# A change to a kernel

A Trainium2 kernel in raw Bass. Each change is traced through the code before it is run; then its result is given, and at the end why.

## The inputs

From the reference program:

~~~python
D_MODEL = 1024
BATCH = 1
SEQ = 256
DEPTH = 2
N_MEM = 256
N_MIXERS = 2
D_MIX = D_MODEL
XA_HEADS = 4
XA_HEAD_DIM = D_MODEL // 16
D_XA = XA_HEADS * XA_HEAD_DIM
D_TOK = D_MIX - D_XA
CONV_WIDTH = 3
ML_HEADS = 4
ML_HEAD_DIM = D_TOK // ML_HEADS
ML_CHUNK = 64
QK_CONV_WIDTH = 4
D_FF = 256 * int(math.ceil(8 * D_MODEL / 3 / 256))
LN_EPS = 1e-5
DEEPNORM_ALPHA = (2.0 * DEPTH) ** 0.25
DEEPNORM_BETA = (8.0 * DEPTH) ** -0.25
N_CONV_LAYERS = (DEPTH + 1) // 2
N_MLSTM_LAYERS = DEPTH // 2
D_IN_CONV = 3 * D_TOK + D_XA
D_IN_MLSTM = 4 * D_TOK + 2 * ML_HEADS + D_XA
DEPTH_2 = 1
CHUNK = 64
MAX_STREAM_CHUNKS = 64
POOL_WINDOWS = (2, 4, 8, 16)
POOL_GROUPS = len(POOL_WINDOWS)
D_POOL = D_MODEL // 2
POOL_GW = D_POOL // POOL_GROUPS
D_CONV = D_MODEL // 2
CONV_WIDTH_2 = 31
N_HEADS = 8
QK_NOPE = 64
QK_ROPE = 32
V_HEAD = 64
Q_LORA = 384
KV_LORA = 256
ROPE_THETA = 10000.0
Q_BLOCK = 128
N_BRANCH = 3
OFF_CONV = D_POOL
OFF_Q = OFF_CONV + 2 * D_CONV
N_EXPERTS = 16
def setup_inputs(seed=0):
    out = dict(first_inputs(seed))
    for name, value in second_inputs(seed + 1).items():
        if name != "x":
            out[name + "_2"] = value
    return out
def setup_inputs(seed=0):
    import zlib
    import numpy as np
    out = dict(_drawn_inputs(seed))
    spreads = {}
    factors = {'head_norm_g': 4.162,
     'b_gate_2': 2.727,
     'conv_b_2': 3.393,
     'conv_ln_g_2': 3.398,
     'conv_ln_b_2': 8.0,
     'q_norm_g_2': 8.0,
     'kv_norm_g_2': 4.369,
     'ln2_b_2': 2.796,
     'pool_scale_2': 5.841}
    for name, (base, spread) in spreads.items():
        noise = np.random.default_rng([zlib.crc32(name.encode()), seed]).standard_normal(out[name].shape)
        drawn = base * np.exp(spread * noise) if base else spread * noise
        out[name] = jnp.asarray(drawn.astype(out[name].dtype))
    for name, factor in factors.items():
        out[name] = (out[name] * factor).astype(out[name].dtype)
    return out
~~~

## The kernel

This version passes the check below. Parts that the changes do not touch are left out, as marked.

~~~python
import collections
import math
from contextlib import ExitStack
import numpy as np
import concourse.bass as bass
from concourse import mybir
from concourse.alu_op_type import AluOpType as ALU
D = 1024
T = 256
FF = 2816
NEXP = 16
NG = 4
# ... lines 13 to 22 left out
    def ffn(gate, up, down, gi, ui, di, chunks, up0, late=None):
# ... lines 24 to 33 left out
    def rows(name, idx, blocks, n0, n1, step=2):
# ... lines 35 to 38 left out
            tiles.append(("w_out", (l,), k, k + 2, 0, D))
# ... lines 40 to 102 left out
POFF = {}
# ... lines 104 to 109 left out
NR, NS, LOOK, OPEN = 4, 4, 2, 0
# ... lines 111 to 113 left out
    def __init__(self, sem, step=1):
        self.sem, self.step, self.value, self.after, self.dry = sem, step, 0, {}, True
    def up(self, *events):
        self.value += self.step
        for event in events:
            self.after[event] = self.value
        return self.sem, self.step
    def at(self, *event):
        return self.sem, self.after.get(event, self.step) if self.dry else self.after[event]
# ... lines 123 to 125 left out
        self.after[event] = self.value
# ... lines 127 to 132 left out
    def wait_ge(self, sem, value):
        if self.met.get(id(sem), 0) < value:
            self.e.wait_ge(sem, value)
            self.met[id(sem)] = value
# ... lines 137 to 150 left out
    def tile(self, look=LOOK):
        self.upto(self.taken + look)
        self.taken += 1
    def ahead(self, look=LOOK):
        self.upto(self.taken + look - 1)
    def rows(self, ntile, hook={}, tail=False, opened=False):
# ... lines 157 to 178 left out
    def __init__(self, ar, at=0):
        self.ar, self.at = ar, at
# ... lines 181 to 184 left out
def program(nc, A, out):
# ... lines 186 to 189 left out
    with ctx:
# ... lines 191 to 201 left out
        mhi = sb("mhi", [128, 8, T], f32r)
        mlo = sb("mlo", [128, 8, T], f32r)
        hf = sb("hf", [128, 2, 2, T])
        hhi = sb("hhi", [128, 2, 2, T], f32r)
        hlo = sb("hlo", [128, 2, 2, T], f32r)
# ... lines 207 to 224 left out
        def P(name, a=0, b=None):
            lo, hi = POFF[name]
            return par[:, lo + a:(hi if b is None else lo + b)]
# ... lines 228 to 255 left out
        place = {}
# ... lines 257 to 286 left out
        sel = arena.take(512)[0:4].rearrange("p (h n) -> p h n", h=4)
        gs = arena.take(5 * T).rearrange("p (s n) -> p s n", s=5)[0:4]
        g_li, g_z, g_e, g_AA, g_em = [gs[:, i, :] for i in range(5)]
        ac = arena.take(16).rearrange("p (t n) -> p t n", t=2)
        wt = arena.take(4 * 384).rearrange("p (h n) -> p h n", h=4)
# ... lines 292 to 299 left out
        den = arena.take(16).rearrange("p (s h t) -> p s h t", s=2, h=4)
# ... lines 301 to 308 left out
        cq = arena.take(2 * 384).rearrange("p (t n) -> p t n", t=2)
        ck = arena.take(2 * 288).rearrange("p (t n) -> p t n", t=2)
# ... lines 311 to 335 left out
        S = [up_wsum[:, 0:384], up_wsum[:, 384:768], tmp.rearrange("p s n -> p (s n)")[:, 0:384]]
# ... lines 337 to 347 left out
        earlier = arena.take(128)
# ... lines 349 to 367 left out
        tok_hi, tok_lo = [z[:, :, :].rearrange("p b n -> p (b n)").rearrange("p (t d) -> p t d", t=2) for z in (mhi, mlo)]
        hT_first = [blocks(flat3(z[:, 0, :, :]), 128) for z in (hhi, hlo)]
        hT_last = [z[:, 0:4, 0:128] for z in (xhi, xlo)]
        y_last = [flat3(z[:, 0, :, :]) for z in (hhi, hlo)]
# ... lines 372 to 382 left out
            w, n = tile_width(t), t[5] - t[4]
            return blocks(whi[i % NS][:, 0:w], n), blocks(wlo[i % NS][:, 0:w], n)
        def part_cols(i, n):
# ... lines 386 to 391 stand in the diff
        def tensor(e):
            need = Need(e)
            st = {"tile": 0, "bank": 0}
            holder = {}
            def mm(o, l, rr, start, stop):
                return e.matmul(o, l, rr, start=start, stop=stop)
            def tr(o, i, n):
                return e.transpose(o, i, ident[0:n, 0:n])
            class Tile:
                def __init__(self, name, n0=None, made=wlo_made):
                    self.i = i = st["tile"]
                    t = tiles[i]
                    assert t[0] == name and (n0 is None or t[4] == n0), (t, name, n0)
                    st["tile"] += 1
                    self.kb, self.k0, self.n, self.made, self.cuts = t[3] - t[2], t[2], t[5] - t[4], made, part_cuts(t)
                    self.hi, self.lo = tile_views(i)
                def wait(self, k):
# ... lines 409 to 411 left out
            def claim(b, *key):
                if b in holder:
                    need.wait_ge(*emptied(holder[b]))
                holder[b] = key
                place[key] = bank_t[b]
                return bank_t[b]
            def bank(*key):
                st["bank"] += 1
                return claim((st["bank"] - 1) % 4, *key)
            def x_rows(n, t=None):
                def wait(k):
                    for t_ in range(2) if t is None else [t]:
                        need.wait_ge(*dve.at("xT", n, k // 4, t_))
                return wait
            def cols(o, w, c0, m, hi, lo, wait):
                for k in range(w.kb):
                    w.wait(k)
                    wait(k)
# ... lines 430 to 434 left out
            def pair(key, w, hi, lo, wait, m=128):
                b = bank(*key)
                for j in range(w.n // m):
                    ins = cols(b[0:m, 256 * j:256 * j + 256], w, m * j, m, hi, lo, wait)
                ins.then_inc(*pe.up(("bank", key), w.used()))
            def parted(key, w, wait):
                for j in range(2):
                    b = bank(*key, j)
                    for k in range(w.kb):
                        w.wait(k)
                        wait(k)
                        wh, wl = w.hi[:, k, 128 * j:128 * j + 128], w.lo[:, k, 128 * j:128 * j + 128]
# ... lines 447 to 450 left out
                            mm(b[:, 256:512], wl, xhi[:, k, :], False, False)
                    ins.then_inc(*pe.up(("bank", (*key, j)), *([w.used()] if j else [])))
# ... lines 453 to 459 stand in the diff
                        wait(k0 + k)
                        lh, ll = hi[:, k0 + k, 128 * t:128 * t + 128], lo[:, k0 + k, 128 * t:128 * t + 128]
                        st_, en = start and k == 0, stop and k == w.kb - 1
                        for o, c0, c1 in outs:
                            mm(o, lh, w.hi[:, k, c0:c1], st_, False)
                        for o, c0, c1 in outs:
                            mm(o, lh, w.lo[:, k, c0:c1], False, False)
                        for o, c0, c1 in outs:
# ... lines 468 to 487 stand in the diff
            def open_take():
                return [Tile("ffn_w_gate"), Tile("ffn_w_up")]
            def open_half(f, ws, t, wait, amid=()):
                b = bank("open", f, t)
                for i, w in enumerate(ws):
                    done = ([("bank", ("open", f, t))] if i else []) + ([w.used()] if t else [])
                    rows_of(w, t, xhi, xlo, 0, [(b[:, 256 * i:256 * i + 256], 0, 256)], True, True, wait, [done] if done else (),
                            amid if i else ())
            def open_turn(f):
# ... lines 497 to 499 left out
                for ff in range(2):
                    for t in range(2):
                        ins = tr(b[:, 256 * ff + 128 * t:256 * ff + 128 * t + 128], hf[:, 0, t, 128 * ff:128 * ff + 128], 128)
                ins.then_inc(*pe.up(("bank", ("openT", f))))
            def ffn(f, n, opened=None):
                pend, y = [], []
                wait_x = x_rows(n)
                def outs(t):
                    return [(y[2 * t + i][:, :], 512 * i, 512 * i + 512) for i in range(2)]
                def down(w, t, c, done=()):
                    s = c % 2
                    rows_of(w, t, hhi[:, s, :, :], hlo[:, s, :, :], 0, outs(t), c == 0, c == CHUNKS - 1,
                            lambda k: need.wait_ge(*dve.at("hlo", f, c)), done)
                for c in range(CHUNKS):
                    if opened and c == 0:
                        open_half(f, opened, 1, wait_x)
# ... lines 516 to 531 left out
            def turn_x(n, t, q):
# ... lines 533 to 537 left out
                ins.then_inc(*pe.up(("bank", ("turn", n, t, q)), ("turned", n, t)))
# ... lines 539 to 541 left out
            def turning(n, t, *at):
                return [(at[q], lambda q=q: turn_x(n, t, q)) for q in range(2)]
# ... lines 544 to 561 left out
            def turn(l, h):
                b = bank("probT", l, h)
                need.wait_ge(*act.at("prob", l, h))
                for m in range(2):
                    for t in range(2):
                        ins = tr(b[:, 256 * m + 128 * t:256 * m + 128 * t + 128], mem_of[l].pbuf[:, h, t, 128 * m:128 * m + 128], 128)
                ins.then_inc(*pe.up(("bank", ("probT", l, h))))
            def value(l, h):
                o = claim(4, "mixed", l) if h == 0 else place["mixed", l]
                p2 = mem_of[l].pT[h % 2]
                need.wait_ge(*act.at("probT", l, h))
                for t in range(2):
                    for m in range(2):
                        c = 256 * t + 64 * h
                        ins = mm(o[:, c:c + 64], p2[:, m, 128 * t:128 * t + 128], vm[:, l, m, 64 * h:64 * h + 64], m == 0, m == 1)
                ins.then_inc(*pe.up(("value", l, h)))
            def finish(l):
                b = bank("mixedT", l)
                need.wait_ge(*dve.at("empty", ("mixed", l)))
                for k in range(2):
                    for t in range(2):
                        ins = tr(b[:, 256 * k + 128 * t:256 * k + 128 * t + 128], ob_m[:, t, 128 * k:128 * k + 128], 128)
                ins.then_inc(*pe.up(("bank", ("mixedT", l))))
            def mix_ready(l):
                return lambda j, k: need.wait_ge(*dve.at("mix", l, j))
            def conv_mixer():
                pair(("q", 0), Tile("w_in_conv", 2304), xhi, xlo, x_rows(1))
                steps = [lambda: (score(0, 0), score(0, 1)), lambda: (score(0, 2), score(0, 3)), lambda: turn(0, 0),
                         lambda: (value(0, 0), turn(0, 1)), lambda: (value(0, 1), turn(0, 2)), lambda: (value(0, 2), turn(0, 3)),
                         lambda: value(0, 3), lambda: finish(0), lambda: None]
                for j in range(3):
                    for i, part in enumerate((1, 2, 0)):
                        pair(("conv", part, j), Tile("w_in_conv", 768 * part + 256 * j), xhi, xlo, x_rows(1))
                        steps.pop(0)()
            def mlstm_mixer():
# ... lines 597 to 601 left out
                def decay_columns():
                    b = bank("decays")
                    need.wait_ge(*dve.at("AA"))
                    need.wait_ge(*act.at("em"))
                    for t in range(2):
# ... lines 607 to 617 stand in the diff
                    b = bank("attend", h)
                    for part in range(2):
                        need.wait_ge(*act.at("qk", (192 * h + 191) // 256, part))
                    at = [(qk[r0 // 256 % 2], r0 // 128 % 2, r0 % 128, (r1 - 1) % 128 + 1) for r0, r1 in rows]
                    for f, ((q_, k_), blk, p0, p1) in enumerate(at):
                        mm(b[:, 0:256], k_[p0:p1, blk, 0:128], q_[p0:p1, blk, :], f == 0, f == 1)
                    for f, ((q_, k_), blk, p0, p1) in enumerate(at):
                        ins = mm(b[:, 256:384], k_[p0:p1, blk, 128:256], q_[p0:p1, blk, 128:256], f == 0, f == 1)
                    ins.then_inc(*pe.up(("bank", ("attend", h))))
                def states(h):
                    b = bank("states", h)
                    s_ = sc[h % 2]
                    need.wait_ge(*dve.at("sc", h))
                    need.wait_ge(*act.at("va"))
                    need.wait_ge(*pool.at("one"))
                    mm(b[:, 0:193], s_[:, 0:128], va_l[:, 0, h, 0:193], True, True)
                    mm(b[:, 256:449], s_[:, 128:256], va_l[:, 0, h, 0:193], True, False)
                    ins = mm(b[:, 256:449], s_[:, 256:384], va_l[:, 1, h, 0:193], False, True)
                    ins.then_inc(*pe.up(("bank", ("states", h))))
# ... lines 637 to 645 stand in the diff
                        steps.pop(0)()
                big_rows("o", "w_in_mlstm", 4, xhi, xlo, lambda j, k: x_rows(4)(k), splits, 2304,
                         {0: lambda: (attend(2), attend(3)), 1: lambda: (states(2), states(3))})
            def mlstm_turned():
                for q in range(3):
# ... lines 651 to 654 left out
                    for k in range(2):
                        for t in range(2):
                            ins = tr(b[:, 256 * k + 128 * t:256 * k + 128 * t + 128], hv[t][:, 128 * (2 * q + k):128 * (2 * q + k) + 128], 128)
# ... lines 658 to 661 left out
            memory_values(0, turning(1, 1, 5, 6))
            conv_mixer()
            big_rows("out0", "w_out", 4, mhi, mlo, mix_ready(0), tail=True, amid=turning(2, 0, 0, 1))
            opened = open_take()
            open_half(1, opened, 0, x_rows(2, 0), turning(2, 1, 5, 6))
            ffn(1, 2, opened)
            turned(3, 0)
            memory_keys(1)
            opened = open_take()
            open_half(2, opened, 0, x_rows(3, 0), turning(3, 1, 5, 6))
            ffn(2, 3, opened)
# ... lines 673 to 679 stand in the diff
            latent = ((0, 384), (384, 672))
            turned(6, 0)
            latents = {"w": [Tile("w_in_2"), Tile("w_in_2")], "y": [claim(4 + j, "y", "latent", j) for j in range(2)]}
            for j, w in enumerate(latents["w"]):
                rows_of(w, 0, xhi, xlo, w.k0, [(latents["y"][i][:, 0:c1 - c0], c0, c1) for i, (c0, c1) in enumerate(latent)], j == 0, False,
# ... lines 685 to 701 stand in the diff
                w = Tile("w_in_2", 0)
                for t in range(2):
                    done = ([("bank", ("pool", t))] if j else []) + ([w.used()] if t else [])
# ... lines 705 to 724 left out
            for i, wdt in ((0, 512), (1, 256)):
                w = Tile("w_uq_2", 512 * i)
                for t in range(2):
                    rows_of(w, t, mhi[:, 4:7, :], mlo[:, 4:7, :], 0, [(y[2 * t + i][:, 0:wdt], 0, wdt)], True, True,
                            lambda k: need.wait_ge(*dve.at("latT", 1, 1)), [[("uq", i), w.used()]] if t else ())
# ... lines 730 to 733 left out
            for t in range(2):
                rows_of(w, t, hhi[:, 0, :, :], hlo[:, 0, :, :], 0, [(y[2 * t + i][:, :], 512 * i, 512 * i + 512) for i in range(2)], True, True,
                        lambda k: need.wait_ge(*dve.at("latT", 1, 1)), [[("y", "ukv", t, 0)], [("y", "ukv", t, 1)] + ([w.used()] if t else [])])
# ... lines 737 to 745 left out
            def project(name, hi, lo, wait, banks):
                for j in range(2):
                    w = Tile(name, 512 * j)
                    for f in range(4):
                        blk = 4 * j + f
                        ins = cols(banks[blk // 2][:, 256 * (blk % 2):256 * (blk % 2) + 256], w, 128 * f, 128, hi, lo, wait)
# ... lines 752 to 756 left out
            project("pool_proj_2", mhi[:, 0:4, :], mlo[:, 0:4, :], lambda k: need.wait_ge(*dve.at("poolT", 3)),
# ... lines 758 to 865 left out
            def experts(v, s):
# ... lines 867 to 876 left out
                def weights(p):
                    b = bank("weights", v, p)
                    need.wait_ge(*s.dve.at("pick", p))
                    need.wait_ge(*dve.at("wgt"))
                    for i in range(2):
                        c = 8 * p + 4 * i
                        for t in range(2):
                            ins = mm(b[:, 4 * i:4 * i + 4], gsel[:, t, 128 * i:128 * i + 128].bitcast(f32), wgt[:, t, c:c + 4], t == 0, t == 1)
                    ins.then_inc(*s.pe.up(("bank", ("weights", v, p))))
# ... lines 886 to 888 left out
                def up(ex):
                    bg, bu = bank("egate", v, ex), bank("eup", v, ex)
                    c0 = 128 * (ex // 4 % 2)
# ... lines 892 to 936 left out
                for ex in range(NEXP + 1):
# ... lines 938 to 942 left out
                    steps = gather(1) if ex == 7 else []
# ... lines 944 to 970 left out
        def scalar(e):
            need = Need(e)
            def took(key):
                return ("empty", key)
            def copy(o, i, **k):
                return e.activation(o, i, ACT.Copy, **k)
            def round_tile(i):
# ... lines 978 to 981 left out
                for n in range(len(part_cuts(t)) - 1):
                    c0, c1 = part_cols(i, n)
# ... lines 984 to 998 left out
            def ffn(f, opened=False, between={}):
                for c in range(CHUNKS):
# ... lines 1001 to 1014 left out
                    for j in range(2):
                        need.wait_ge(*pe.at("bank", ("up", f, c, j)))
                        copy(corr[j], place["up", f, c, j][:, 256:512]).then_inc(*act.up(("ucorr", f, c, j)))
# ... lines 1018 to 1021 left out
                    for j in range(2):
# ... lines 1023 to 1025 left out
                        copy(hhi[:, s, j, :], hf[:, s, j, :]).then_inc(*act.up(("hhi", f, c, j)))
                w.tile()
                w.tile(1)
            def turned(n, t, qs=(0, 1)):
                for q in qs:
                    need.wait_ge(*pe.at("bank", ("turn", n, t, q)))
                    copy(xhi[:, 4 * q:4 * q + 4, 128 * t:128 * t + 128],
                         blocks(place["turn", n, t, q][:, :], 128)).then_inc(*act.up(("xhi", n, q, t)))
# ... lines 1034 to 1043 left out
            def mem_round(l):
                need.wait_ge(*mem_in.at("memT", l))
                for q in range(4):
                    copy(mhi[:, 2 * q:2 * q + 2, :], memT[:, 2 * q:2 * q + 2, :]).then_inc(*act.up(("memhi", l, q)))
# ... lines 1048 to 1057 left out
            def score(l, h):
                m = mem_of[l]
                need.wait_ge(*dve.at("mx", l, h))
                for t in range(2):
                    ins = e.activation(m.pbuf[:, h, t, :], place["score", l, h][:, 256 * t:256 * t + 256], ACT.Exp,
                                       bias=m.mx[:, 2 * h + t:2 * h + t + 1], scale=0.125, accum_out=m.sm[:, 2 * h + t:2 * h + t + 1])
                ins.then_inc(*act.up(("prob", l, h), took(("score", l, h))))
            def turn(l, h):
                if h > 1:
                    need.wait_ge(*pe.at("value", l, h - 2))
                from_bank(("probT", l, h), mem_of[l].pT[h % 2].rearrange("p m n -> p (m n)"), flat, ("probT", l, h))
            def finish(l):
                need.wait_ge(*pe.at("bank", ("mixedT", l)))
                copy(mhi[:, 6:8, :], blocks(place["mixedT", l][:, :], 256)).then_inc(*act.up(("mixhi", l, 0)))
            def conv_mixer():
                query(0)
                steps = [lambda: (score(0, 0), score(0, 1)), lambda: (score(0, 2), score(0, 3)), lambda: turn(0, 0), lambda: turn(0, 1),
                         lambda: turn(0, 2), lambda: turn(0, 3), lambda: None, lambda: finish(0), lambda: None]
                for j in range(3):
# ... lines 1077 to 1080 left out
                    steps.pop(0)()
                    w.tile()
                    steps.pop(0)()
                    w.tile()
                    steps.pop(0)()
                    need.wait_ge(*dve.at("gated", j))
                    copy(mhi[:, 2 * j:2 * j + 2, :], cacc[j % 2]).then_inc(*act.up(("mixhi", 0, 1 + j)))
            def mlstm_mixer():
                w.tile()
                query(1)
                def decays():
                    need.wait_ge(*dve.at("absz"))
                    e.activation(g_e, g_e, ACT.Exp, scale=-1.0).then_inc(*act.up(("expz",)))
                    need.wait_ge(*act.at("expz"))
# ... lines 1095 to 1107 stand in the diff
                    need.wait_ge(*pe.at("bank", ("head", j, part)))
                    if j:
                        need.wait_ge(*dve.at("taps", j - 1, part))
                    copy(zp[part][:, :, 3:259], blocks(b[:, :], 256)).then_inc(*act.up(("zp", j, part)))
                    if j > 1:
                        need.wait_ge(*pe.at("bank", ("attend", 1)))
                    for f in range(2):
                        blk = 6 * part + 2 * j + f
                        ins = copy(q_[:, f, :], b[:, 256 * f:256 * f + 256], scale=qwt[:, blk, 3:4])
# ... lines 1117 to 1121 left out
                def states(h):
                    b = place["states", h]
                    need.wait_ge(*dve.at("den", h))
                    for t in range(2):
                        copy(hb[:, t, h, :], b[:, 256 * t:256 * t + 192],
                             scale=den[:, 1, h, t:t + 1]).then_inc(*act.up(("hb", h, t), *([took(("states", h))] if t else [])))
                w.rows(4, {0: decays, 1: lambda: (score(1, 0), score(1, 1)), 2: lambda: score(1, 2), 3: lambda: score(1, 3)})
                for t in range(2):
                    need.wait_ge(*pe.at("y", "v", t, 1))
# ... lines 1131 to 1144 stand in the diff
                    need.wait_ge(*dve.at("sc", 3))
                    for i in range(2):
                        e.activation(og[:, t, 384 * i:384 * i + 384], place["y", "o", 2 * t + i][:, 0:384],
                                     ACT.Sigmoid).then_inc(*act.up(took(("y", "o", 2 * t + i)), ("og", t, i)))
            def mlstm_turned():
                for q in range(3):
                    need.wait_ge(*pe.at("bank", ("headT", q)))
                    copy(mhi[:, 2 * q:2 * q + 2, :], blocks(place["headT", q][:, :], 256)).then_inc(*act.up(("mixhi", 1, 1 + q)))
# ... lines 1153 to 1163 left out
            copy(xhi[:, 0:4, :], xTr[:, 0:4, :]).then_inc(*act.up(("xhi", 0, 0, 0), ("xhi", 0, 0, 1)))
            w.upto(0)
            need.wait_ge(*xT2_in.at("xT"))
            copy(xhi[:, 4:8, :], xTr[:, 4:8, :]).then_inc(*act.up(("xhi", 0, 1, 0), ("xhi", 0, 1, 1)))
# ... lines 1168 to 1220 left out
            w.rows(4, opened=True)
            for t in range(2):
                need.wait_ge(*pe.at("y", "latent", t, 1))
                for i, wdt in ((0, 384), (1, 256)):
                    if t or i:
# ... lines 1226 to 1244 stand in the diff
            for t in range(2):
                from_bank(("pool", t), up_[:, t, :], flat, ("up", t))
            for i, wdt in ((0, 512), (1, 256)):
                w.tile()
                need.wait_ge(*pe.at("uq", i))
                for t in range(2):
                    o = qf[:, t, :, :].rearrange("p h n -> p (h n)")[:, 512 * i:512 * i + wdt]
                    copy(o, place["y", "uq", 2 * t + i][:, 0:wdt]).then_inc(*act.up(("qf", i, t), took(("y", "uq", 2 * t + i))))
# ... lines 1253 to 1256 left out
            for t in range(2):
                need.wait_ge(*pe.at("y", "ukv", t, 1))
                for i in range(2):
                    yv = place["y", "ukv", 2 * t + i][:, :].rearrange("p (h n) -> p h n", h=4)
                    copy(kf[:, t, 4 * i:4 * i + 4, 0:64], yv[:, :, 0:64])
                    copy(va_s[:, t, 4 * i:4 * i + 4, :], yv[:, :, 64:128]).then_inc(*act.up(("kf", t), took(("y", "ukv", 2 * t + i))))
                need.wait_ge(*dve.at("kr", t))
                copy(kf[:, t, :, 64:96], kr[:, t, :].unsqueeze(1).to_broadcast([128, 8, 32])).then_inc(*act.up(("kf", t)))
            gate = {"n": 0}
            def gate_half():
# ... lines 1267 to 1272 left out
                e.activation(gate_t[n][j][:, 256 * f:256 * f + 256], place["gate", n, j, f][:, 0:256], ACT.Identity if n else ACT.Sigmoid,
                             bias=P("b_gate", blk, blk + 1)).then_inc(*act.up(("gate", n, j), took(("gate", n, j, f))))
            def gate_sigmoid(n, j):
                o = gate_t[n][j]
                need.wait_ge(*act.at("gate", n, j))
                e.activation(o, o, ACT.Sigmoid).then_inc(*act.up(("gates", n, j)))
            for n in range(8):
                gate_half()
                if n == 1:
                    for i in range(2):
                        need.wait_ge(*pe.at("bank", ("poolw", i)))
                        for g in (2 * i, 2 * i + 1):
                            copy(mhi[:, g, :], place["poolw", i][:, 256 * (g % 2):256 * (g % 2) + 256],
                                 scale=P("pool_scale", g, g + 1)).then_inc(*act.up(("poolhi", i)))
# ... lines 1287 to 1313 left out
            for q in range(2):
                need.wait_ge(*pe.at("bank", ("headsT", q)))
                copy(mhi[:, 2 * q:2 * q + 2, :], blocks(place["headsT", q][:, :], 256)).then_inc(*act.up(("headshi", q)))
            gate_half()
            need.wait_ge(*dve.at("normed"))
            for k in range(4):
                e.activation(ca[:, k, :], ca[:, k, :], ACT.Silu, bias=P("conv_lb", k, k + 1),
                             scale=P("conv_g", k, k + 1)).then_inc(*act.up(("ca", k)))
            need.wait_ge(*act.at("ca", 3))
            copy(mhi[:, 4:8, :], ca).then_inc(*act.up(("convhi",)))
# ... lines 1324 to 1327 left out
            w.tile()
            for j in range(4):
                gate_sigmoid(1, j)
# ... lines 1331 to 1337 stand in the diff
            need.wait_ge(*pool.at("m02", 3))
            load_gb(6, 7)
            need.wait_ge(*p_in.at("pT"))
            copy(hhi[:, 0, :, :], pTr).then_inc(*act.up(("pThi",)))
            w.rows(4, tail=True)
# ... lines 1343 to 1355 left out
            e.activation(affT, place["router",][0:16, 0:256], ACT.Sigmoid).then_inc(*act.up(("aff",), took(("router",))))
            for t in range(2):
                need.wait_ge(*dve.at("x", 7, t, 1))
                copy((mhi, mlo)[0][:, :, :].rearrange("p b n -> p (b n)")[:, D * t:D * t + D], x[:, t, :]).then_inc(*act.up(("tokhi", t)))
            need.wait_ge(*pool.at("sel4"))
            copy(s_of, sel4).then_inc(*act.up(("s_of",)))
# ... lines 1362 to 1365 left out
            for t in range(2):
                for i in range(2):
                    need.wait_ge(*pe.at("y", "pleg", t, i))
                    e.activation(half_of(pg, t, i), place["y", "pleg", 2 * t + i][:, :],
                                 ACT.Sigmoid).then_inc(*act.up(took(("y", "pleg", 2 * t + i)), ("pg", t)))
            def experts(v, s):
# ... lines 1372 to 1379 left out
                def up(ex):
                    for _ in range(4):
                        w.tile()
                    need.wait_ge(*s.pe.at("up", ex))
                    if ex > 1:
                        need.wait_ge(*s.dve.at("hT", ex - 2))
                    e.activation(flat3(hf[:, ex % 2, :, :]), place["egate", v, ex][:, :],
                                 ACT.Silu).then_inc(*s.act.up(("silu", ex), took(("egate", v, ex))))
                    w.ahead()
                def turn_h(ex):
# ... lines 1390 to 1394 left out
                    copy(hT_of(ex)[0], blocks(place["hT", v, ex][:, :], 128)).then_inc(*s.act.up(("hThi", ex)))
                def take(c, n):
# ... lines 1397 to 1403 left out
                    copy(y_of(c, n)[0], place["ey", v, c, n][:, :]).then_inc(*s.act.up(("yhi", c, n)))
                for step in gather(0):
                    step()
                for ex in range(NEXP + 1):
# ... lines 1408 to 1410 left out
                    steps = gather(1) if ex == 7 else []
# ... lines 1412 to 1446 left out
        def vector(e):
            need = Need(e)
            def took(key):
                return ("empty", key)
            def rest_tile(i):
# ... lines 1452 to 1454 left out
                for n in range(len(part_cuts(tiles[i])) - 1):
                    c0, c1 = part_cols(i, n)
# ... lines 1457 to 1460 left out
            def rest(lo, src, hi, event, scale=None):
                need.wait_ge(*act.at(*event))
                if scale is None:
                    return e.tensor_tensor(lo, src, hi.bitcast(f32), ALU.subtract)
                return e.scalar_tensor_tensor(out=lo, in0=src, scalar=scale, in1=hi.bitcast(f32), op0=ALU.mult, op1=ALU.subtract)
# ... lines 1466 to 1492 left out
                        then(e.tensor_tensor(corr[j], corr[j], place["up", f, c, j][:, 0:256], ALU.add), took(("up", f, c, j)))
# ... lines 1494 to 1603 left out
            def scale(l):
# ... lines 1605 to 1613 left out
            def finish(l):
                rest(mlo[:, 6:8, :], blocks(place["mixedT", l][:, :], 256), mhi[:, 6:8, :],
                     ("mixhi", l, 0)).then_inc(*dve.up(("mix", l, 0), took(("mixedT", l))))
            def conv_mixer():
                w.tile()
                steps = [lambda: (score(0, 0), score(0, 1)), lambda: (score(0, 2), score(0, 3)), lambda: None, lambda: None, lambda: None,
# ... lines 1620 to 1649 left out
            def mlstm_mixer():
# ... lines 1651 to 1681 left out
                def attend(h):
                    need.wait_ge(*pe.at("bank", ("attend", h)))
                    need.wait_ge(*pool.at("decay", h))
                    if h > 1:
                        need.wait_ge(*pe.at("bank", ("states", h - 2)))
                    e.scalar_tensor_tensor(out=sc[h % 2], in0=place["attend", h][:, 0:384], scalar=192.0 ** -0.5, in1=wt[:, h, :],
                                           op0=ALU.mult, op1=ALU.mult).then_inc(*dve.up(("sc", h), took(("attend", h))))
                def states(h):
                    nd = blocks(place["states", h][:, :], 256)[:, :, 192]
                    need.wait_ge(*pe.at("bank", ("states", h)))
                    then(e.scalar_tensor_tensor(out=den[:, 0, h, :], in0=nd, scalar=-1.0, in1=ac[:, :, 4 + h], op0=ALU.mult, op1=ALU.max))
                    then(e.tensor_tensor(den[:, 0, h, :], nd, den[:, 0, h, :], ALU.max))
                    e.reciprocal(den[:, 1, h, :], den[:, 0, h, :]).then_inc(*dve.up(("den", h)))
                    for t in range(2):
                        need.wait_ge(*act.at("hb", h, t))
                        ins = e.bn_stats(hst[:, t, h, :], hb[:, t, h, :])
                    then(ins)
                    for t in range(2):
                        ins = e.bn_aggr(hmv[:, t, h, :], hst[:, t, h, :])
                    then(ins)
                    e.tensor_scalar(hve[:, 0, h, :], hmv[:, :, h, 1], LN_EPS, None, ALU.add).then_inc(*dve.up(("hve", h)))
                w.rows(4, {0: decays, 1: lambda: (score(1, 0), score(1, 1)), 2: lambda: (decay_columns(), score(1, 2)),
                           3: lambda: score(1, 3)})
                steps = [lambda: None, lambda: None, lambda: attend(0), lambda: states(0), lambda: (attend(1), scale(1)),
# ... lines 1706 to 1720 left out
            def mlstm_turned():
# ... lines 1722 to 1772 left out
            for t in range(2):
                for i, o, wdt in ((0, cq, 384), (1, ck, 256)):
                    e.tensor_scalar(o[:, t, 0:wdt], place["y", "latent", 2 * t + i][:, 0:wdt], ss[:, 4 + 2 * t + i:5 + 2 * t + i], None,
                                    ALU.mult).then_inc(*dve.up(("lat", t, i), *([] if i else [took(("y", "latent", 2 * t))])))
            need.wait_ge(*dve.at("lat", 1, 1))
# ... lines 1778 to 1789 left out
            def conv_some(n):
                for _ in range(min(n, len(taps))):
                    b, tap = taps.pop(0)
                    need.wait_ge(*dve.at("zc", b // 2))
                    if tap == 0:
                        ins = e.tensor_scalar(ca[:, b, :], zc[:, b, 0:256], dwt[:, b, 0:1], P("conv_b", b, b + 1), ALU.mult, ALU.add)
# ... lines 1796 to 1800 left out
            def glu(j):
                need.wait_ge(*act.at("sg", j))
                need.wait_ge(*pe.at("bank", ("glu", 0, j)))
                need.wait_ge(*pool.at("zc"))
# ... lines 1805 to 1817 stand in the diff
            conv_some(5)
            glu(1)
            conv_some(4)
# ... lines 1821 to 1832 left out
            for i, (a, c) in enumerate(((x1, cb_), (x2, sb_), (x2, cb_), (x1, sb_))):
# ... lines 1834 to 1842 left out
            for n in range(8):
                gate_half()
                if n == 1:
                    for g in range(4):
                        rest(mlo[:, g, :], place["poolw", g // 2][:, 256 * (g % 2):256 * (g % 2) + 256], mhi[:, g, :], ("poolhi", g // 2),
                             P("pool_scale", g, g + 1)).then_inc(*dve.up(("poolT", g), *([took(("poolw", g // 2))] if g % 2 else [])))
# ... lines 1849 to 1899 left out
            rest(mlo[:, 4:8, :], ca, mhi[:, 4:8, :], ("convhi",)).then_inc(*dve.up(("convT",)))
            for i in range(2):
                w.tile()
                for j in (2 * i, 2 * i + 1):
                    need.wait_ge(*pe.at("projected", "mla_proj_2", i))
# ... lines 1905 to 1917 stand in the diff
            w.rows(4, tail=True)
            layer_norm(7, "out2", False, gb_in.at("gb", 6), [lambda: w.tile(1)])
            w.tile()
            for t in range(2):
                rest((mhi, mlo)[1][:, :, :].rearrange("p b n -> p (b n)")[:, D * t:D * t + D], x[:, t, :],
                     mhi[:, :, :].rearrange("p b n -> p (b n)")[:, D * t:D * t + D], ("tokhi", t)).then_inc(*dve.up(("token", t)))
# ... lines 1924 to 1970 left out
            def experts(v, s):
# ... lines 1972 to 1987 left out
                def weights(p):
                    need.wait_ge(*s.pe.at("bank", ("weights", v, p)))
                    e.tensor_copy(wsl[:, 8 * p:8 * p + 8],
                                  place["weights", v, p][:, 0:8]).then_inc(*s.dve.up(("wsl", p), took(("weights", v, p))))
                def up(ex):
                    for _ in range(4):
                        w.tile()
                    hs = flat3(hf[:, ex % 2, :, :])
                    need.wait_ge(*s.act.at("silu", ex))
                    need.wait_ge(*s.dve.at("wsl", ex // 8))
                    e.scalar_tensor_tensor(out=hs, in0=place["eup", v, ex][:, :], scalar=wsl[:, ex:ex + 1], in1=hs, op0=ALU.mult,
                                           op1=ALU.mult).then_inc(*s.dve.up(("h", ex), took(("eup", v, ex))))
                    w.ahead()
                def turn_h(ex):
                    hi, lo = hT_of(ex)
# ... lines 2003 to 2005 left out
                def take(c, n):
                    hi, lo = y_of(c, n)
# ... lines 2008 to 2086 left out
        def gpsimd(e):
# ... lines 2088 to 2117 left out
            def weights(h):
                need.wait_ge(*act.at("decay", h))
                for c in (0, 256):
                    ins = e.affine_select(out=wt[:, h, c:c + 128], in_=wt[:, h, c:c + 128], compare_op=ALU.is_ge, fill=0.0, base=0,
                                          pattern=[[1, 128]], channel_multiplier=-1)
                ins.then_inc(*pool.up(("decay", h)))
# ... lines 2124 to 2181 left out
        def sync(e):
            need = Need(e)
            def load(i, c0=0, c1=None, landed=None):
                w = tile_width(tiles[i])
                src = A["ws"][offs[i]:offs[i] + 128 * w].rearrange("(p c) -> p c", c=w)
                c1 = w if c1 is None else c1
# ... lines 2188 to 2237 left out
        for engine in (tensor, scalar, vector, gpsimd, sync):
# ... lines 2239 to 2265 left out
def lay_out(inputs):
    a = {k: np.asarray(v) for k, v in inputs.items()}
    parts = []
    for name, idx, k0, k1, n0, n1 in weight_tiles():
# ... lines 2270 to 2274 left out
    def put(name, v):
        lo, hi = POFF[name]
# ... lines 2277 to 2321 left out
~~~

## The check

Each version is built for the chip and then run in the instruction-level simulator with its race detector on. The run must end, and the outputs must be finite and agree with the reference within bounds. A version can fail by a data race, a semaphore race, a deadlock, NaN or inf, wrong values, a read of memory that it has not written, or a refusal by the build. The simulator fills memory that was never written with NaN and refuses most reads of bytes that still belong to an earlier tile. The race detector takes semaphore waits and drains, with what follows from them, as order. Queue order serves between TensorE's matmuls and transposes, except in the row-tile case below; on another engine it does not order a compute instruction's write after an earlier compute instruction's read, whatever the distance. It also counts as data races, when nothing orders them, two engines on one PSUM bank and 32-partition quadrant, reads included; two matmuls from different row tiles of one tiling mode into one bank and quadrant; and two Pool instructions in which different Q7 cores both read or both write the same 16 partitions, the cores being counted from each operand's start partition. A wait on an engine's compute instruction covers its earlier compute instructions. Most reads of SBUF or PSUM bytes last written under another tensor's name are refused, padding included.

## Change 1, to the kernel above

~~~diff
--- before.py
+++ after.py
@@ -386,6 +386,7 @@
             t = tiles[i]
             cuts, n_ = part_cuts(t), t[5] - t[4]
             return cuts[n] * n_, cuts[n + 1] * n_
+        LATENT_BANKS = (((0, 0), (0, 1)), ((0, 2), (1, 0)), ((1, 1),))
         again = 56
         def conv_taps():
             return [(b, w) for j in range(2) for w in range(31) for b in (2 * j, 2 * j + 1)]
@@ -453,7 +454,7 @@
             def rows_of(w, t, hi, lo, k0, mine, start, stop, wait, done=(), amid=()):
                 for i, outs in enumerate([[o] for o in mine] if stop else [mine]):
                     for k in range(w.kb):
-                        for at, step in amid if i == len(mine) - 1 else ():
+                        for at, step in amid if not stop or i == len(mine) - 1 else ():
                             if k == at:
                                 step()
                         w.wait(k)
@@ -468,20 +469,23 @@
                             ins = mm(o, ll, w.hi[:, k, c0:c1], False, en)
                     if i < len(done):
                         ins.then_inc(*pe.up(*done[i]))
-            def big_rows(tag, name, ntile, hi, lo, wait, splits=((0, 512), (512, 1024)), n0=None, hook={}, tail=False, amid=(), opened=None):
-                y = [claim(4 + j, "y", tag, j) for j in range(2 if opened else 0, 4)]
-                y = opened["y"] + y if opened else y
-                outs = [[(y[2 * t + i][:, 0:c1 - c0], c0, c1) for i, (c0, c1) in enumerate(splits)] for t in range(2)]
+            def big_rows(tag, name, ntile, hi, lo, wait, splits=((0, 512), (512, 1024)), n0=None, hook={}, tail=False, amid=(), first_amid=(),
+                         opened=None):
+                y = opened["y"] if opened else [claim(4 + j, "y", tag, j) for j in range(2)]
+                outs = [[(y[i][:, 0:c1 - c0], c0, c1) for i, (c0, c1) in enumerate(splits)], None]
                 for group in row_groups(ntile, tail, opened):
                     begun = opened and group[0] == 0
                     ws = opened["w"] if begun else [Tile(name, n0) for _ in group]
                     for t in range(1 if begun else 0, 2):
+                        if outs[t] is None:
+                            y = [claim(6 + j, "y", tag, 2 + j) for j in range(2)]
+                            outs[t] = [(y[i][:, 0:c1 - c0], c0, c1) for i, (c0, c1) in enumerate(splits)]
                         for j, w in zip(group, ws):
                             stop = j == ntile - 1
                             done = [[("y", tag, t, i)] for i in range(2)] if stop else [[]]
                             done[-1] += [w.used()] if t else []
                             rows_of(w, t, hi, lo, w.k0, outs[t], j == 0, stop, lambda k, j=j: wait(j, k), done if stop or t else (),
-                                    amid if stop and t else ())
+                                    amid if stop and t else first_amid if j == 0 and t else ())
                     for j in group:
                         if j in hook:
                             hook[j]()
@@ -607,11 +611,13 @@
                         for i, s in enumerate((g_li, g_em)):
                             ins = tr(b[:, 8 * t + 4 * i:8 * t + 4 * i + 4], s[:, 128 * t:128 * t + 128], 4)
                     ins.then_inc(*pe.up(("bank", ("decays",))))
-                def weights(h):
-                    b = bank("decay", h)
+                def weights(i):
+                    b = claim(5 + i, "decay", i)
                     need.wait_ge(*dve.at("AA"))
                     need.wait_ge(*pool.at("sel"))
-                    mm(b[:, 0:256], sel[:, h, :], g_AA, True, True).then_inc(*pe.up(("bank", ("decay", h))))
+                    for j in range(2):
+                        ins = mm(b[:, 256 * j:256 * j + 256], sel[:, 2 * i + j, :], g_AA, True, True)
+                    ins.then_inc(*pe.up(("bank", ("decay", i))))
                 def attend(h):
                     rows = [(192 * h, 192 * h + 128), (192 * h + 128, 192 * h + 192)] if h % 2 == 0 else [
                         (192 * h, 192 * h + 64), (192 * h + 64, 192 * h + 192)]
@@ -637,9 +643,9 @@
                 splits = ((0, 384), (384, 768))
                 big_rows("v", "w_in_mlstm", 4, xhi, xlo, lambda j, k: x_rows(4)(k), splits, 1536,
                          {1: lambda: (score(1, 0), score(1, 1)), 2: lambda: (decay_columns(), score(1, 2)), 3: lambda: score(1, 3)})
-                steps = [lambda: (turn(1, 0), weights(0)), lambda: (value(1, 0), turn(1, 1), weights(1)),
-                         lambda: (attend(0), value(1, 1), turn(1, 2)), lambda: (states(0), value(1, 2), turn(1, 3), weights(2)),
-                         lambda: (attend(1), value(1, 3), weights(3)), lambda: (states(1), finish(1))]
+                steps = [lambda: (turn(1, 0), weights(0), weights(1)), lambda: (value(1, 0), turn(1, 1)),
+                         lambda: (value(1, 1), turn(1, 2), attend(0)), lambda: (states(0), value(1, 2), turn(1, 3)),
+                         lambda: (value(1, 3), attend(1)), lambda: (states(1), finish(1))]
                 for j in range(3):
                     for part in range(2):
                         pair(("head", j, part), Tile("w_in_mlstm", 768 * part + 256 * j), xhi, xlo, x_rows(4))
@@ -673,7 +679,7 @@
             turned(4, 0)
             memory_values(1, turning(4, 1, 5, 6))
             mlstm_mixer()
-            big_rows("out1", "w_out", 4, mhi, mlo, mix_ready(1), hook={0: mlstm_turned}, tail=True, amid=turning(5, 0, 0, 1))
+            big_rows("out1", "w_out", 4, mhi, mlo, mix_ready(1), tail=True, first_amid=[(1, mlstm_turned)], amid=turning(5, 0, 0, 1))
             opened = open_take()
             open_half(3, opened, 0, x_rows(5, 0), turning(5, 1, 5, 6))
             ffn(3, 5, opened)
@@ -685,17 +691,20 @@
                         x_rows(6, 0))
             turned(6, 1)
             big_rows("latent", "w_in_2", 4, xhi, xlo, lambda j, k: x_rows(6)(k), latent, opened=latents)
-            def glu(j):
+            def glu(j, between=lambda: None):
                 pair(("glu", 0, j), Tile("w_in_2", 512 + 256 * j), xhi, xlo, x_rows(6))
+                between()
                 pair(("glu", 1, j), Tile("w_in_2", 1024 + 256 * j), xhi, xlo, x_rows(6))
-            glu(0)
-            for i, o, nb in ((0, cq, 3), (1, ck, 2)):
-                for k in range(nb):
-                    b = bank("latentT", i, k)
-                    need.wait_ge(*dve.at("lat", 1, i))
-                    for t in range(2):
-                        ins = tr(b[:, 128 * t:128 * t + 128], o[:, t, 128 * k:128 * k + 128], 128)
-                    ins.then_inc(*pe.up(("bank", ("latentT", i, k))))
+            def latents_turned():
+                for n, blks in enumerate(LATENT_BANKS):
+                    b = claim((4, 6, 5)[n], "latentT", n)
+                    for f, (i, k) in enumerate(blks):
+                        need.wait_ge(*dve.at("lat", 1, i))
+                        for t in range(2):
+                            c = 256 * f + 128 * t
+                            ins = tr(b[:, c:c + 128], (cq, ck)[i][:, t, 128 * k:128 * k + 128], 128)
+                    ins.then_inc(*pe.up(("bank", ("latentT", n))))
+            glu(0, latents_turned)
             glu(1)
             rows_p = [bank("pool", t) for t in range(2)]
             for j in range(2):
@@ -1095,13 +1104,14 @@
                     e.activation(g_e, g_e, ACT.Ln, bias=1.0).then_inc(*act.up(("lnz",)))
                     need.wait_ge(*dve.at("AAB"))
                     e.activation(g_em, g_em, ACT.Exp, scale=-1.0).then_inc(*act.up(("em",)))
-                def weights(h):
-                    b = place["decay", h]
-                    need.wait_ge(*pe.at("bank", ("decay", h)))
+                def weights(i):
+                    need.wait_ge(*pe.at("bank", ("decay", i)))
                     need.wait_ge(*dve.at("empty", ("decays",)))
-                    e.activation(wt[:, h, 0:256], b[:, 0:256], ACT.Exp, bias=ac[:, 0, h:h + 1], scale=-1.0)
-                    e.activation(wt[:, h, 256:384], b[:, 128:256], ACT.Exp, bias=ac[:, 1, h:h + 1],
-                                 scale=-1.0).then_inc(*act.up(("decay", h), took(("decay", h))))
+                    for h in (2 * i, 2 * i + 1):
+                        b = place["decay", i][:, 256 * (h % 2):256 * (h % 2) + 256]
+                        e.activation(wt[:, h, 0:256], b, ACT.Exp, bias=ac[:, 0, h:h + 1], scale=-1.0)
+                        e.activation(wt[:, h, 256:384], b[:, 128:256], ACT.Exp, bias=ac[:, 1, h:h + 1],
+                                     scale=-1.0).then_inc(*act.up(("decay", h), *([took(("decay", i))] if h % 2 else [])))
                 def head(j, part):
                     b = place["head", j, part]
                     q_ = qk[j % 2][part]
@@ -1131,14 +1141,15 @@
                     for i in range(2):
                         copy(va_l[:, t, 2 * i:2 * i + 2, 0:192],
                              blocks(place["y", "v", 2 * t + i][:, 0:384], 192)).then_inc(*act.up(took(("y", "v", 2 * t + i)), ("va",)))
-                steps = [lambda: (turn(1, 0), weights(0)), lambda: (turn(1, 1), weights(1)), lambda: turn(1, 2),
-                         lambda: (states(0), turn(1, 3), weights(2)), lambda: weights(3), lambda: (states(1), finish(1))]
+                steps = [lambda: (turn(1, 0), weights(0), weights(1)), lambda: turn(1, 1), lambda: turn(1, 2),
+                         lambda: (states(0), turn(1, 3)), lambda: None, lambda: (states(1), finish(1))]
                 for j in range(3):
                     for part in range(2):
                         w.tile()
                         head(j, part)
                         steps.pop(0)()
                         head_silu(j, part)
+                e.activation(den[:, 0, 0, 0:1], den[:, 1, 0, 0:1], ACT.Sigmoid)
                 w.rows(4, {1: lambda: (states(2), states(3))})
                 for t in range(2):
                     need.wait_ge(*pe.at("y", "o", t, 1))
@@ -1226,19 +1237,21 @@
                         need.wait_ge(*act.at("squares", t if i else 0, 0 if i else 1))
                     e.activation(junk[:, 0:wdt], place["y", "latent", 2 * t + i][:, 0:wdt], ACT.Square,
                                  accum_out=ss[:, 2 * t + i:2 * t + i + 1]).then_inc(*act.up(("squares", t, i)))
-            def glu(j):
+            def glu(j, between=lambda: None):
                 w.tile()
+                between()
                 w.tile()
                 need.wait_ge(*pe.at("bank", ("glu", 1, j)))
                 if j:
                     need.wait_ge(*dve.at("zc", 0))
                 e.activation(sg, place["glu", 1, j][:, :], ACT.Sigmoid).then_inc(*act.up(("sg", j), took(("glu", 1, j))))
-            glu(0)
-            for i, nb, g in ((0, 3, "q_g"), (1, 2, "kv_g")):
-                for k in range(nb):
-                    need.wait_ge(*pe.at("bank", ("latentT", i, k)))
-                    copy(mhi[:, 4 + k, :] if i == 0 else hhi[:, 0, k, :], place["latentT", i, k][:, 0:256],
-                         scale=P(g, k, k + 1)).then_inc(*act.up(("lathi", i, k)))
+            def latents_turned():
+                for n, blks in enumerate(LATENT_BANKS):
+                    need.wait_ge(*pe.at("bank", ("latentT", n)))
+                    for f, (i, k) in enumerate(blks):
+                        copy(mhi[:, 4 + k, :] if i == 0 else hhi[:, 0, k, :], place["latentT", n][:, 256 * f:256 * f + 256],
+                             scale=P(("q_g", "kv_g")[i], k, k + 1)).then_inc(*act.up(("lathi", i, k)))
+            glu(0, latents_turned)
             glu(1)
             w.tile()
             w.tile()
@@ -1331,7 +1344,7 @@
             need.wait_ge(*dve.at("convT"))
             e.dma_start(pTr, blocks(A["pT"][:, :], T)).then_inc(*p_in.up(("pT",)))
             for i in range(2):
-                w.tile()
+                w.tile(LOOK + i)
                 for j in (2 * i, 2 * i + 1):
                     need.wait_ge(*dve.at("sum", j))
                     copy(mhi[:, 2 * j:2 * j + 2, :], mgb[:, 2 * j:2 * j + 2, :]).then_inc(*act.up(("mergedhi", j)))
@@ -1805,13 +1818,15 @@
                 e.tensor_tensor(zc[:, 2 * j:2 * j + 2, 30:286], blocks(sg, 256), blocks(place["glu", 0, j][:, :], 256),
                                 ALU.mult).then_inc(*dve.up(("zc", j), took(("glu", 0, j))))
             w.tile()
+            for n, blks in enumerate(LATENT_BANKS):
+                need.wait_ge(*act.at("lathi", *blks[-1]))
+                for f, (i, k) in enumerate(blks):
+                    hi, lo = (mhi[:, 4 + k, :], mlo[:, 4 + k, :]) if i == 0 else (hhi[:, 0, k, :], hlo[:, 0, k, :])
+                    rest(lo, place["latentT", n][:, 256 * f:256 * f + 256], hi, ("lathi", i, k),
+                         P(("q_g", "kv_g")[i], k, k + 1)).then_inc(*dve.up(("latT", i, k), *(
+                             [took(("latentT", n))] if f == len(blks) - 1 else [])))
             w.tile()
             glu(0)
-            for i, nb, g in ((0, 3, "q_g"), (1, 2, "kv_g")):
-                for k in range(nb):
-                    hi, lo = (mhi[:, 4 + k, :], mlo[:, 4 + k, :]) if i == 0 else (hhi[:, 0, k, :], hlo[:, 0, k, :])
-                    rest(lo, place["latentT", i, k][:, 0:256], hi, ("lathi", i, k),
-                         P(g, k, k + 1)).then_inc(*dve.up(("latT", i, k), took(("latentT", i, k))))
             w.tile()
             conv_some(5)
             w.tile()
@@ -1905,13 +1920,14 @@
                     need.wait_ge(*act.at("gates", 2, j))
                     e.tensor_tensor(G2[j], G2[j], place["y", "mla", j][:, :], ALU.mult).then_inc(*dve.up(("m2", j), took(("y", "mla", j))))
             for i in range(2):
-                w.tile()
+                w.tile(LOOK + i)
                 for j in (2 * i, 2 * i + 1):
                     need.wait_ge(*pe.at("projected", "conv_proj_2", i))
                     need.wait_ge(*act.at("gates", 1, j))
                     then(e.tensor_tensor(G1[j], G1[j], place["convp", j][:, :], ALU.mult), took(("convp", j)))
                     need.wait_ge(*pool.at("m02", j))
                     e.tensor_tensor(G0[j], G0[j], G1[j], ALU.add).then_inc(*dve.up(("sum", j)))
+                for j in (2 * i, 2 * i + 1):
                     rest(mlo[:, 2 * j:2 * j + 2, :], mgb[:, 2 * j:2 * j + 2, :], mhi[:, 2 * j:2 * j + 2, :],
                          ("mergedhi", j)).then_inc(*dve.up(("merged", j)))
             rest(hlo[:, 0, :, :], pTr, hhi[:, 0, :, :], ("pThi",)).then_inc(*dve.up(("pT",)))
~~~

### Trace

1. Hunks in order.
 - A new constant LATENT_BANKS.
 - `rows_of`: the `amid` test becomes `not stop or i == len(mine) - 1`.
 - `big_rows`: claims 4 and 5 first, 6 and 7 at the first t=1, and gains `first_amid`.
 - Tensor `weights(i)`: two heads per bank, banks 5 and 6.
 - Tensor mLSTM steps reordered.
 - `mlstm_turned` moves from `hook` to `first_amid`.
 - Tensor `latents_turned`: banks 4, 6, 5, between the two pairs of glu(0).
 - Scalar `weights(i)` and its steps; one Sigmoid into `den`.
 - Scalar `latents_turned` between the two `w.tile()` of glu(0).
 - `w.tile(LOOK + i)` on scalar and vector; vector rests for latentT moved; the merged rests split into their own loop.

2. `big_rows`. For "out1", j=0 t=0: `y = [claim(4 + j, "y", tag, j) ...]` gives banks 4 and 5. At t=1 `outs[1] is None`, so banks 6 and 7 are claimed under keys 2 and 3, the keys that scalar and vector read. Later groups find `outs[1]` set. For "latent", `opened["y"]` has keys 0 and 1, the loop begins at t=1, and 6 and 7 get keys 2 and 3. Claims happen later than before, so no new wait precedes an older one. Hooks run after a whole group, t=1 included, so none sees an unclaimed key.

3. `first_amid=[(1, mlstm_turned)]`. With j=0, stop is False, so `rows_of` makes one trip with i=0, and `not stop` lets the step run once at k=1. Does the wait for the heads need something PE has yet to do? The old hook 0 ran it before any tile with `mix` 1 or above. Tile 0 waits on `dve.at("mix", 1, 0)`, raised in `finish(1)`. The only thing now missing at the call is `used` of tile 0. Rounding needs that for tile 0+NS = 4, while scalar and vector have LOOK=2 in hand. The transposes go through `bank`, banks 0 to 3, away from the open sums in 4 to 7. This closes.

4. Decay banks. `claim(5 + i, "decay", i)` waits for ("y","v",1) and ("y","v",2) to be emptied. Scalar raises both in the `va_l` loop before its steps begin, so no cycle. The bank's halves are written by two start=True matmuls; the second clears bits, not data, as the Trainium skill's PSUM page says, and nothing accumulates there. Scalar waits `pe.at("bank", ("decay", i))`, reached by the second matmul, then reads columns 0:256 for h=2i and 256:512 for 2i+1. `took(("decay", i))` rides on the odd head only, after both reads. Events ("decay", 0..3) still rise for Pool. "o" later claims 5 and 6 after those takes.

5. mLSTM order, rotating banks A to D.
 - Tensor: head00 A, turn0 B; head01 C, turn1 D; head10 A, turn2 B, attend0 C; head11 D, states0 A, turn3 B; head20 C, attend1 D; head21 A, states1 B, finish C.
 - Scalar trip 2 needs turn2, which follows value(1,1) and comes before attend0. Trip 3 waits `dve.at("den", 0)`: PE states0 needs sc 0, hence attend0 and Pool decay 0, both earlier.
 - Scalar head(2,0) waits for attend(1). PE reaches it after value(1,3), which needs probT 3 from scalar trip 3. attend(1) needs qk block 1 from the silu of trip 3. No cycle.
 - head20 reuses C after vector's attend(0), its trip 2; head21 reuses A after scalar's states(0). Vector's (attend(1), scale(1)) finds value(1,3) already issued.

6. The Sigmoid: `e.activation(den[:, 0, 0, 0:1], den[:, 1, 0, 0:1], ...)`. Is the source written? Vector's reciprocal wrote it and scalar waited `dve.at("den", 0)` in states(0). The overwritten den[:,0,0,0] was last read by that same reciprocal, which the wait covers. states(2) and states(3) write other h columns. Function tables change no value. Closes.

7. latentT, tensor. n=0 takes bank 4 (y latent 0), n=1 bank 6 (y latent 2); vector raises both with `lat`. n=2 takes bank 5, y latent 1, whose take is not printed: the loop raises takes for i=0 only. If the take stood after vector's new latentT wait, PE would stop. The lines after `need.wait_ge(*dve.at("lat", 1, 1))` are left out. `ck` is 288 wide while `lat` fills 256, but where the rope columns are read is not shown. It stays an open risk.
 Data waits: n=1 waits lat(1,0) and lat(1,1); n=2 waits lat(1,1). Offsets 256f+128t stay within 512.

8. Do scalar and vector meet on one bank? Vector waits `act.at("lathi", *blks[-1])` per bank, the last scalar read of it, before its first rest. The take is on the last block. Indices agree: mhi 4, 5, 6 and hhi 0, 1 with matching gains. Earlier PE readers of mhi and hhi are covered, since scalar waits on the later latentT instruction.

9. Queue order around glu(0): scalar tile, latents, tile, sigmoid; vector tile, latents, tile, glu. PE pair(glu 0,0) needs a tile rounded by lookahead; pair(glu 1,0) likewise. The pool rows then need banks of glu(0,0) and glu(1,0), emptied by vector and scalar without PE's later work. Five `bank` calls removed shift all later rotating claims equally; a claim of fixed banks 0 to 3 in left-out lines is unseen. The uq waits `latT(1,1)`, still the last rest event.

10. `w.tile(LOOK + i)`. At i=1, taken=c1, so rounding reaches c1+3, which needs slot of c0 free. Scalar has passed sum(0) and vector `projected conv_proj_2, 0`, so PE's use of c0 does not depend on them. Raw slot 4 back is also c0, consumed on both. Vector waits scalar's rounding after mergedhi(1), and scalar has sum(0) and sum(1) by then. Later `rows` calls find the tile made.

11. Split merged loop: sum(j), sum(j+1), then rests. Scalar needs only the sums. mhi/mlo 4:8 are overwritten at i=1, after `projected conv_proj_2, 1` has ended PE's reads. Closes.

12. No printed line yields a fault. The riskiest new accesses are the two-engine reads of the latentT banks, closed by `need.wait_ge(*act.at("lathi", *blks[-1]))`. The leftover doubt is bank 5's unseen release, which would be a deadlock. The forecast is a pass.

Verdict before the run: it passes the check (chance of passing: 83 in 100).

### Result

The version passed the check. It also gave the right result on a Trainium2 chip.

## Why change 1 passed

A near version failed with a data race:

~~~text
PsumBankConflict: PSUM bank conflict (core 0): DVE READ(psy0) and the earlier Activation READ(psy0) both use PSUM bank 4, partitions 0-31, and nothing orders them: the earlier instruction is Activation instruction #848 and engine DVE is only synchronized with Activation instructions through #847.
Prior Instruction I-2395 : ACT Activation out=[dt.float32r@mhi_set+1280:[[2048, 128], [1, 256]]] in=[dt.float32@psy0_set+256:[[512, 128], [1, 256]], 0, dt.float32@par_set+231:[[1277, 128], [1, 1]], 0] func=ActivationFunctionType.Copy  update:S[s_act]++1
[cut]
~~~

From that version to this one:

~~~diff
--- before.py
+++ after.py
@@ -1820,4 +1820,5 @@
             w.tile()
             for n, blks in enumerate(LATENT_BANKS):
+                need.wait_ge(*act.at("lathi", *blks[-1]))
                 for f, (i, k) in enumerate(blks):
                     hi, lo = (mhi[:, 4 + k, :], mlo[:, 4 + k, :]) if i == 0 else (hhi[:, 0, k, :], hlo[:, 0, k, :])
~~~

The easiest place to break is the packed latent banks. `LATENT_BANKS` puts two transposed blocks in one PSUM bank: blocks (0, 0) and (0, 1) both sit in bank 4. Scalar copies them one after the other from `place["latentT", n][:, 256 * f:256 * f + 256]`, and vector's `rest` reads the same bank. `rest` waits only for its own block's `lathi`. That leaves the other half unprotected: vector could start on columns 0:256 while scalar still reads 256:512.

The near version did that. Its message names a scalar copy reading `psy0_set+256` and writing `mhi_set+1280`. With 256 columns per block this is `mhi[:, 5, :]`, so block (0, 1), Activation instruction #848. Vector was synchronized only through #847, likely the copy of block (0, 0). The message does not print vector's operands, so its read is likely the first `rest` of n = 0.

The one line that differs, `need.wait_ge(*act.at("lathi", *blks[-1]))`, makes vector wait for scalar's last copy from each bank before its first `rest`. The release `took(("latentT", n))` rides on the last block only.

The deciding rule comes from the check and the message: two engines on one PSUM bank and quadrant, reads included, need an order. The Trainium skill's PSUM page says such reads collide on trn2 too, even at disjoint columns. The near version on a chip: not run.

The trace in hindsight. The forecast was right. Step 8 decided it, by quoting the per-bank wait and seeing that it precedes vector's first `rest` and covers scalar's last read. Step 7 left open the release of bank 5, whose take is not printed; the pass settles that the claim does not hang. Step 9 left open any fixed claims of banks 0 to 3 in left-out lines; the pass shows no fault from them. Step 3 rested on the unprinted grouping of `row_groups` and order of the `w_out` tiles, and step 11 on the unprinted conv projection call.

To carry over. When several blocks that two engines read are packed into one PSUM bank and quadrant, check that the second engine's reads are ordered against all of the first engine's accesses to that bank and quadrant, not just those to its own block.
